# A change to a kernel

A Trainium2 kernel in raw Bass. Each change is traced through the code before it is run; then its result is given, and at the end why.

## The inputs

From the reference program:

~~~python
D_MODEL = 1024
BATCH = 1
SEQ = 512
DEPTH = 1
CHUNK = 64
QBLOCK = 128
PEER_BLOCK = 128
D_MIX = D_MODEL
SSD_WIDTH = D_MIX // 2
SSD_HEAD_DIM = 64
SSD_HEADS = SSD_WIDTH // SSD_HEAD_DIM
SSD_GROUPS = 2
SSD_HPG = SSD_HEADS // SSD_GROUPS
SSD_STATE = 128
SSD_CONV = 4
SSD_CONV_CH = SSD_WIDTH + 2 * SSD_GROUPS * SSD_STATE
DIFF_WIDTH = D_MIX - SSD_WIDTH
DIFF_HEAD_DIM = 64
DIFF_HEADS = DIFF_WIDTH // (2 * DIFF_HEAD_DIM)
ROPE_THETA = 10000.0
IN_WIDTH = SSD_WIDTH + SSD_CONV_CH + SSD_HEADS + 3 * DIFF_WIDTH
PEER_HEADS = 8
PEER_NKEYS = 128
PEER_EXPERTS = PEER_NKEYS * PEER_NKEYS
PEER_TOPK = 16
PEER_QDIM = 256
PEER_HALF = PEER_QDIM // 2
PLE_DIM = 256
EPS = 1e-6
kernel_name = "hybrid_ssd_diffattn_peer_block"
~~~

The reference program's inputs, by name, type and shape:

~~~text
x: float32 [1, 512, 1024]
p: float32 [1, 1, 512, 256]
positions: int32 [1, 512]
norm_mix_g: float32 [1, 1024]
w_in: float32 [1, 1024, 3080]
conv_w: float32 [1, 4, 1024]
conv_b: float32 [1, 1024]
dt_bias: float32 [1, 8]
a_log: float32 [1, 8]
d_skip: float32 [1, 8]
ssd_norm_g: float32 [1, 512]
q_norm_g: float32 [1, 64]
k_norm_g: float32 [1, 64]
lam_vecs: float32 [1, 4, 64]
diff_norm_g: float32 [1, 128]
w_out: float32 [1, 1024, 1024]
norm_ffn_g: float32 [1, 1024]
peer_wq: float32 [1, 1024, 2048]
peer_k1: float32 [1, 128, 128]
peer_k2: float32 [1, 128, 128]
peer_u: float32 [1, 16384, 1024]
peer_v: float32 [1, 16384, 1024]
ple_proj: float32 [1, 256, 1024]
ple_norm_g: float32 [1, 1024]
ple_gate_norm_g: float32 [1, 1024]
ple_gate_w: float32 [1, 1024, 1024]
~~~

## The kernel

This version passes the check below. Parts that the changes do not touch are left out, as marked.

~~~python
import math
from contextlib import ExitStack
import numpy as np
import concourse.bass as bass
from concourse import mybir
F32 = mybir.dt.float32
F32R = mybir.dt.float32r
I32 = mybir.dt.int32
U32 = mybir.dt.uint32
ALU = mybir.AluOpType
ACT = mybir.ActivationFunctionType
AX = mybir.AxisListType
P = 128
T = 512
D = 1024
TB = T // P
DC = D // P
HD = 64
SSD_H, SSD_G, SSD_N, SSD_W = 8, 2, 128, 512
HPG = SSD_H // SSD_G
TAPS = 4
DIFF_H = 4
CHUNK = 64
XBC_C = 1024 // P
PH, NK, TOPK = 8, 128, 16
LISTS = 2 * PH
PAIRS = PH * TOPK
ROW_LEN = [TOPK // (i + 1) for i in range(TOPK)]
CAND = sum(ROW_LEN)
LONG_ROWS = sum(n > 1 for n in ROW_LEN)
# ... lines 31 to 34 left out
LOWEST = -3.0e38
# ... lines 36 to 40 left out
K_ID, K_TRI, K_NEG, K_IOTA, K_URO, K_NRO, K_INV = 0, 128, 256, 384, 512, 640, 704
K_END = 736
R_DTB, R_ALOG, R_DSK, R_QG, R_KG, R_LAM, R_DG, R_SG = 0, 8, 16, 24, 88, 152, 408, 536
R_END = 1048
C_MIX, C_FFN, C_GATE, C_CW, C_CB = 0, 8, 16, 24, 56
C_END = 64
UR = 4
GT = 32
STEP_TOK = 8
# ... lines 50 to 52 left out
DT = T - P
U_RING = 4
DOTS_1, DOTS_T, DOTS_J = 3, 16, 12
DOT_AT = (1, 2, 3, 4, 5, 6, 8, 9, 11, 12, 14, 16, 17, 19, 20, 22)
def reached(eng, sem, value):
    if not (isinstance(value, int) and value <= 0):
        eng.wait_ge(sem, value)
class Line:
    def __init__(self, eng, sem):
        self.eng, self.sem, self.count, self.last = eng, sem, {}, None
    def did(self, ins, sem=None):
        sem = sem or self.sem
        n = self.count[id(sem)] = self.count.get(id(sem), 0) + 1
        ins.then_inc(sem, 1)
        self.last = (sem, n)
    def settle(self):
        self.eng.wait_ge(*self.last)
def col(ap, i):
    return ap[:, i:i + 1]
def spread_last(ap, n):
    return ap.unsqueeze(len(ap.shape)).to_broadcast([*ap.shape, n])
# ... lines 74 to 82 left out
class Weights:
# ... lines 84 to 86 left out
        self.raw = sb(f"{tag}_w_raw", [P, 2, DC, self.WIDTH])
        self.hi = sb(f"{tag}_w_hi", [P, 2, DC, self.WIDTH], F32R)
        self.lo = sb(f"{tag}_w_lo", [P, 2, DC, self.WIDTH], F32R)
        self.loaded, self.hi_ready, self.lo_ready, self.used = (
            [new_sem(f"{tag}_w_{n}{i}") for i in range(2)] for n in ("loaded", "hi_ready", "lo_ready", "used"))
# ... lines 92 to 95 left out
    def cut(self, pool):
# ... lines 97 to 108 left out
def product(pe, out, left, right, made=None):
# ... lines 110 to 113 left out
        pe.matmul(out, left(0, d), right(0, d), start=(d == 0), stop=False)
        pe.matmul(out, left(0, d), right(1, d), start=False, stop=False)
        last = pe.matmul(out, left(1, d), right(0, d), start=False, stop=(d == n_blocks - 1))
    return last
def turn_blocks(pe, bank, name, made, per_block, src, ident):
    outs = [bank.take(pe, name, c) for c in range(DC)]
# ... lines 120 to 160 left out
class Banks:
    def __init__(self, psum, tiles, sems, done):
        self.psum, self.sems, self.done = psum, sems, done
# ... lines 164 to 166 left out
    def at(self, *name):
# ... lines 168 to 177 left out
def mixer(nc, shared, io):
# ... lines 179 to 182 left out
    with ExitStack() as ctx:
# ... lines 184 to 193 left out
        psum = ctx.enter_context(nc.psum_tensor("m_psum", [P, 8, 512], F32))
        bank = Banks(psum, mixer_tiles(), sem, sem["pe_tile"])
# ... lines 196 to 199 left out
        rows = sb("m_rows", [P, R_END])
# ... lines 201 to 213 left out
        posf = sb("m_posf", [P, TB])
# ... lines 215 to 234 left out
        ident = con[:, K_ID:K_ID + P]
# ... lines 236 to 246 left out
        def _(sp):
# ... lines 248 to 251 left out
            sp.dma_start(rows[:, :], io["rows"]).then_inc(sem["const_loaded"], 16)
# ... lines 253 to 262 left out
        def _(pool):
# ... lines 264 to 269 left out
        def _(pe):
# ... lines 271 to 311 left out
            for t in range(TB):
                tok = slice(t * P, (t + 1) * P)
# ... lines 314 to 349 left out
                if t == 1:
                    pe.wait_ge(sem["qk_ready"], 4 * TB)
                    for i in range(2 * DIFF_H):
                        out = bank.take(pe, "qkT", i)
                        which, hh = i // DIFF_H, i % DIFF_H
# ... lines 355 to 359 left out
            for i in range(len(units) + 2):
                if i < len(units):
                    b, hh = units[i]
# ... lines 363 to 369 left out
                if 0 <= i - 1 < len(units):
                    b, hh = units[i - 1]
# ... lines 372 to 376 left out
                if 0 <= i - 2:
                    b, hh = units[i - 2]
# ... lines 379 to 392 left out
        def _(act):
            me = Line(act, sem["act_line"])
# ... lines 395 to 421 left out
            for i in range(2 * TB):
                src = bank.filled(act, "v", i)[:, 0:256]
                half, t = i // TB, i % TB
# ... lines 425 to 435 left out
            for t in range(TB):
                act.wait_ge(sem["ncs_ready"], t + 1)
                me.did(act.activation(dts[:, X_ECS, t, :], dts[:, X_NCS, t, :], ACT.Exp, scale=-1.0), sem["ecs_ready"])
                for g in range(SSD_G):
# ... lines 440 to 445 left out
                    for r in range(HPG):
                        hh = g * HPG + r
# ... lines 448 to 460 left out
            for i in range(len(units) + 2):
                if i < len(units):
                    b, hh = units[i]
# ... lines 464 to 471 left out
                if 0 <= i - 1 < len(units):
                    b, hh = units[i - 1]
# ... lines 474 to 478 left out
                if 0 <= i - 2:
                    b, hh = units[i - 2]
# ... lines 481 to 488 left out
        def _(dve):
            me = Line(dve, sem["dve_line"])
            def step(ins, s=None):
                me.did(ins, s)
                me.settle()
# ... lines 494 to 542 left out
            DT = lambda i: dts[:, i, :, :]
# ... lines 544 to 564 left out
            for i in range(4 * TB):
                w, half, t = i // (2 * TB), i // TB % 2, i % TB
# ... lines 567 to 570 left out
                two = lambda ap: ap.rearrange("p (h two r) -> p h two r", two=2, r=32)
                ra, rb = ropeA[:, i % 2, 0:256], ropeB[:, i % 2, 0:256]
                q4, a4, b4 = two(src), two(ra), two(rb)
# ... lines 574 to 625 left out
            for i, (b, hh) in enumerate(units):
# ... lines 627 to 638 left out
                step(dve.scalar_tensor_tensor(attn[:, i % 2, 0:kend], prob[:, i % 2, 1, 0:kend], rd[:, 7:8], attn[:, i % 2, 0:kend],
                                              ALU.mult, ALU.add), sem["attn_ready"])
# ... lines 641 to 650 left out
            step(dve.tensor_scalar(msq[:, 8:24], ssq[:, 8:24], 1.0 / P, EPS, ALU.mult, ALU.add), sem["fin_ms"])
# ... lines 652 to 654 left out
            for t in range(TB):
# ... lines 656 to 659 left out
                for hh in range(DIFF_H):
                    me.did(dve.scalar_tensor_tensor(mix[:, t, SSD_W + hh * P:SSD_W + (hh + 1) * P], qn[:, t, 0, hh * P:(hh + 1) * P],
                                                    col(rstdq, 8 + 4 * t + hh), rows[:, R_DG:R_DG + P], ALU.mult, ALU.mult),
                           sem["mix_ready"] if hh == DIFF_H - 1 else None)
            for c in range(DC):
                dve.wait_ge(sem["high_ready"], DC + c + 1)
                me.did(dve.tensor_tensor(nT_lo[:, c, :], bank.at("yT", c), nT_hi[:, c, :].bitcast(F32), ALU.subtract), sem["nT_ready"])
            dve.wait_ge(sem["x_again"], 16 * TB)
            for n in range(4):
                for t in range(TB):
                    src = bank.filled(dve, "h", n * TB + t)[:, 0:256]
                    hv = h[:, t, n * 256:(n + 1) * 256]
                    me.did(dve.tensor_tensor(hv, hv, src, ALU.add), sem["h_ready"])
    new_sem.free()
def retrieval(nc, shared, io, h_dram):
    h, con, cols, hn_hi, hn_lo, scores = (shared[k] for k in ("h", "con", "cols", "hn_hi", "hn_lo", "scores"))
    new_sem = Semaphores(nc)
    with ExitStack() as ctx:
# ... lines 678 to 681 left out
        psum = ctx.enter_context(nc.psum_tensor("r_psum", [P, 8, 512], F32))
# ... lines 683 to 685 left out
        bank = Banks(psum, tiles, sem, sem["pe_tile"])
        weights = Weights(sb, new_sem, "r", LISTS // 2)
# ... lines 688 to 693 left out
        ident = con[:, K_ID:K_ID + P]
# ... lines 695 to 697 left out
        def _(sp):
# ... lines 699 to 706 left out
        def _(pool):
            weights.cut(pool)
        @block.tensor
        def _(pe):
            turn_blocks(pe, bank, "nT", sem["xn_ready"], 1, lambda t, c: xn(t)[:, c * P:(c + 1) * P], ident)
# ... lines 712 to 720 left out
            pe.wait_ge(sem["qT_ready"], LISTS)
# ... lines 722 to 728 left out
        def _(act):
            me = Line(act, sem["act_line"])
            for t in range(TB // 2):
                me.did(act.activation(xn(t), h[:, t, :], ACT.Square, accum_out=col(ss, t)), sem["sumsq_ready"])
            act.wait_ge(sem["ms_ready"], 1)
            me.did(act.activation(root, ms, ACT.Sqrt), sem["root_ready"])
            for c in range(DC):
                src = bank.filled(act, "nT", c)
                me.did(act.activation(hn_hi[:, c, :], src, ACT.Copy, scale=col(cols, C_FFN + c)), sem["high_ready"])
            act.wait_ge(sem["row_ready"], 1)
            for f in range(LISTS):
                src = bank.filled(act, "q", f)
                me.did(act.copy(qx[:, f, :], src), sem["qT_ready"])
        @block.vector
        def _(dve):
            me = Line(dve, sem["dve_line"])
            for t in range(TB // 2, TB):
                me.did(dve.tensor_tensor_reduce(xn(t), h[:, t, :], h[:, t, :], 1.0, 0.0, ALU.mult, ALU.add, col(ss, t)), sem["sumsq_ready"])
            dve.wait_ge(sem["sumsq_ready"], TB)
            me.did(dve.tensor_scalar(ms, ss, 1.0 / D, EPS, ALU.mult, ALU.add), sem["ms_ready"])
# ... lines 749 to 751 left out
            for t in range(TB):
                me.did(dve.tensor_scalar(xn(t), h[:, t, :], col(rstd, t), None, ALU.mult), sem["xn_ready"])
# ... lines 754 to 759 left out
            me.settle()
            me.did(dve.tensor_tensor(h[:, TB - 1, :], xn(0), gain[:, :], ALU.mult), sem["row_ready"])
            for i in range(TB * LISTS // 4):
                src = bank.filled(dve, "s", i)
                me.did(dve.tensor_copy(scores[:, i // 4, (i % 4) * 4:(i % 4) * 4 + 4, :], src.rearrange("p (l k) -> p l k", k=NK)),
                       sem["scores_ready"])
    new_sem.free()
def experts(nc, shared, io, act_dram, gate_dram, h_dram):
# ... lines 768 to 774 stand in the diff
    LOOP_C = LOOP_A + 8 * n_body
    OUTS = 2 * (TB - 1)
    new_sem = Semaphores(nc)
    with ExitStack() as ctx:
        sb = lambda n, s, d=F32: ctx.enter_context(nc.sbuf_tensor(n, s, d))
        S = lambda n: new_sem("s_" + n)
        ring = lambda n, k: [S(f"{n}{i}") for i in range(k)]
        tile_loaded, hi_ready, lo_ready, tile_used, act_ready, act_stored = (
            ring(n, UR) for n in ("tile_loaded", "hi_ready", "lo_ready", "tile_used", "act_ready", "act_stored"))
        spread_ready, gates_summed, gates_copied = (ring(n, 2) for n in ("spread_ready", "gates_summed", "gates_copied"))
# ... lines 785 to 799 stand in the diff
        hi = sb("s_hi", [P, UR, D], F32R)
        lo = sb("s_lo", [P, UR, D], F32R)
        acts = sb("s_acts", [P, UR, DT])
        w_hi = sb("s_whi", [P, 2, UR, DT], F32R)
        w_lo = sb("s_wlo", [P, 2, UR, DT], F32R)
        gtile = sb("s_gtile", [P, 2, NK, GT])
# ... lines 806 to 828 stand in the diff
        u_row = sb("s_u_row", [P, PAIRS], U32)
        v_row = sb("s_v_row", [P, PAIRS], U32)
        w0 = sb("s_w0", [P, PAIRS])
        dots = sb("s_dots", [P, PAIRS])
        dot_slot = sb("s_dot_slot", [P, 24])
        besti = sb("s_besti", [P, LISTS, TOPK], U32)
        pos = sb("s_pos", [P, PH, TOPK], U32)
        found = sb("s_found", [P, TB, 3, PAIRS])
        zsum = sb("s_zsum", [P, 2, TB * PH])
        v_rows = io["v_t"].rearrange("i p d -> (i p) d")
        ident, iota = con[:, K_ID:K_ID + P], con[:, K_IOTA:K_IOTA + P]
        block = ctx.enter_context(nc.Block())
        @block.sync
        def _(sp):
            def store_acts(step, s, turn):
                sp.wait_ge(act_ready[s], turn)
                sp.dma_start(act_dram[step], acts[:, s, :]).then_inc(act_stored[s], 16)
            def load_values(g):
                for s in range(UR):
                    sp.wait_ge(lo_ready[s], g + turns)
                    sp.dma_start(raw[:, s, :], io["v_t"][g * UR + s]).then_inc(tile_loaded[s], 16)
                    if isinstance(g, int) and g == 0:
                        store_acts(n_steps - UR + s, s, turns)
            def load_weights(g, par, used):
                reached(sp, wlo_ready[par], used)
                sp.dma_start(a_in[:, par, :, :], act_dram[bass.ds(g * UR, UR)].rearrange("i p t -> p i t")).then_inc(in_loaded[par], 16)
                sp.dma_start(g_in[:, par, :, :, :], gate_dram[:, :, bass.ds(g * UR, UR), :].rearrange("g p i t -> p g i t")).then_inc(in_loaded[par], 16)
            for s in range(UR):
                sp.dma_start(raw[:, s, :], io["u_t"][s]).then_inc(tile_loaded[s], 16)
            with sp.Fori(1, turns) as it:
                for s in range(UR):
                    sp.wait_ge(lo_ready[s], it)
                    sp.dma_start(raw[:, s, :], io["u_t"][it * UR + s]).then_inc(tile_loaded[s], 16)
                    store_acts(it * UR + (s - UR), s, it)
            for tile in range(2):
                sp.wait_ge(gates_stored[tile], 16 * n_body)
# ... lines 865 to 869 left out
            for s in range(UR):
                sp.wait_ge(act_stored[s], 16 * turns)
            sp.wait_ge(dots_ready, 1)
            sp.dma_start(h[:, 0, :], h_dram[0]).then_inc(h0_loaded, 16)
# ... lines 874 to 882 left out
        def _(pool):
            pair_no = 0
            def low_part(n):
                s, it = n % UR, n // UR
                pool.wait_ge(hi_ready[s], it + 1)
                reached(pool, tile_used[s], it)
                pool.tensor_tensor(lo[:, s, :], raw[:, s, :], hi[:, s, :].bitcast(F32), ALU.subtract).then_inc(lo_ready[s], 1)
            def gather():
# ... lines 891 to 895 left out
                pool.indirect_dma_start(rows[s], None, io["u_rows"], bass.IndirectOffsetOnAxis(ap=u_row[:, c:c + 1], axis=0),
                                        bounds_check=NK * NK - 1).then_inc(row_loaded[s], 16)
                pair_no += 1
            def due(n):
                in_a, in_b = DOTS_1 + (TB - 1) * DOTS_T, DOTS_J * n_body
                for start, end, before, count in ((FIRST_GATHER, EXP_AT, 0, in_a), (LOOP_A, LOOP_C, in_a, in_b),
                                                  (LOOP_C, n_steps, in_a + in_b, PAIRS - in_a - in_b)):
                    if n < end:
                        return before + max(0, min(count, (n - start + 3) * count // (end - start)))
            for n in range(n_steps):
                low_part(n)
                while pair_no < due(n):
# ... lines 908 to 915 stand in the diff
                reached(pool, vrow_added[k], g)
                pool.indirect_dma_start(vrows[:, k, :], None, v_rows, bass.IndirectOffsetOnAxis(ap=v_row[:, n:n + 1], axis=0),
                                        bounds_check=NK * NK - 1).then_inc(vrow_loaded[k], 16)
        @block.tensor
# ... lines 920 to 929 stand in the diff
                score(0, s)
            with pe.Fori(1, TURN_AT // UR) as it:
                for s in range(UR):
                    score(it, s)
# ... lines 934 to 940 stand in the diff
                    score(it, s)
            def spread_and_score(j):
# ... lines 943 to 953 stand in the diff
                spread_and_score(j)
            with pe.Fori(LOOP_C // UR, turns) as it:
                for s in range(UR):
                    score(it, s)
            def sum_values(g, par, turn, first=False, final=False):
                pe.wait_ge(wlo_ready[par], turn)
                for s in range(UR):
                    pe.wait_ge(lo_ready[s], g + (turns + 1))
                    for o in range(OUTS):
                        t, half = o // 2, o % 2
                        for m, (ww, vv) in enumerate(((w_hi, hi), (w_hi, lo), (w_lo, hi))):
# ... lines 965 to 973 stand in the diff
            with pe.Fori(1, turns // 2 - 1) as i:
                sum_values(2 * i, 0, i + 1)
                sum_values(2 * i + 1, 1, i + 1)
            sum_values(turns - 2, 0, turns // 2)
            sum_values(turns - 1, 1, turns // 2, final=True)
        @block.scalar
        def _(act):
            def split(it, s):
                act.wait_ge(tile_loaded[s], 16 * it + 16)
                reached(act, tile_used[s], it)
                reached(act, lo_ready[s], it)
                act.copy(hi[:, s, :], raw[:, s, :]).then_inc(hi_ready[s], 1)
# ... lines 986 to 992 stand in the diff
                split((s + 2) // UR, (s + 2) % UR)
                gelu(0, s)
            with act.Fori(1, EXP_AT // UR) as it:
                for s in range(UR):
                    split(it + (s + 2) // UR, (s + 2) % UR)
                    gelu(it, s)
            act.wait_ge(dve_line, TB * OPS)
            act.activation(found[:, :, 2, :], found[:, :, 2, :], ACT.Exp).then_inc(exp_ready, 1)
            with act.Fori(EXP_AT // UR, LOOP_A // UR) as it:
                for s in range(UR):
                    split(it + (s + 2) // UR, (s + 2) % UR)
# ... lines 1004 to 1021 stand in the diff
                steps(j)
            with act.Fori(LOOP_C // UR, turns) as it:
                for s in range(UR):
                    split(it + (s + 2) // UR, (s + 2) % UR)
                    gelu(it, s)
            def high_weights(par, turn, used):
                reached(act, tile_used[UR - 1], used)
                act.wait_ge(wg_ready[par], turn)
                act.copy(w_hi[:, par, :, :], a_in[:, par, :, :]).then_inc(whi_ready[par], 1)
# ... lines 1031 to 1035 left out
                    split(g + (turns + 1), 0)
                    split(g + (turns + 1), 1)
            high_weights(0, 1, 0)
            act.wait_ge(dots_ready, 1)
            act.activation(w0[:, :], dots[:, :], ACT.Gelu).then_inc(w0_gelu, 1)
            high_values(0, 1, 1)
            with act.Fori(1, turns // 2) as i:
                high_values(2 * i - 1, 0, i + 1)
                high_values(2 * i, 1, i + 1)
# ... lines 1045 to 1054 stand in the diff
                n_waits = 0
                def wait():
# ... lines 1057 to 1063 stand in the diff
                did(dve.tensor_copy(s_cur[:, :, :], scores[:, t, :, :]))
                wait()
                for l in range(LISTS):
                    did(dve.max(best[:, l, 0:8], s_cur[:, l, :]))
                wait()
                for l in range(LISTS):
                    did(dve.max_index(besti[:, l, 0:8], best[:, l, 0:8], s_cur[:, l, :]))
                wait()
                for l in range(LISTS):
                    did(dve.match_replace(s_cur[:, l, :], best[:, l, 0:8], s_cur[:, l, :], LOWEST))
                wait()
                for l in range(LISTS):
                    did(dve.max(best[:, l, 8:16], s_cur[:, l, :]))
                wait()
                for l in range(LISTS):
# ... lines 1079 to 1111 stand in the diff
                                      top[:, :, 0:1].to_broadcast([P, PH, TOPK]), ALU.subtract))
                wait()
                for half in range(2):
                    hs = slice(4 * half, 4 * half + 4)
                    io50 = iota[:, 0:CAND].unsqueeze(1).unsqueeze(1).to_broadcast([P, 4, TOPK, CAND])
                    did(dve.tensor_tensor(match, io50, spread_last(posf[:, hs, :], CAND), ALU.is_equal))
                    wait()
                    did(dve.tensor_tensor(match, match, cid[:, hs, :].unsqueeze(2).to_broadcast([P, 4, TOPK, CAND]), ALU.mult))
                    wait()
                    did(dve.tensor_reduce(posf[:, hs, :], match, AX.X, ALU.add))
                    wait()
                did(dve.tensor_copy(idi[:, 0, :], posf[:, :, :].rearrange("p h k -> p (h k)")))
                wait()
                did(dve.tensor_scalar(idi[:, 1, :], idi[:, 0, :], 7, None, ALU.arith_shift_right))
                did(dve.tensor_scalar(idi[:, 2, :], idi[:, 0, :], NK - 1, None, ALU.bitwise_and))
                wait()
                did(dve.tensor_copy(found[:, t, 0:2, :], idi[:, 1:3, :]))
                wait()
                if n_dots:
                    dve.wait_ge(dotted[(DOTS_1 + n_dots - 1) % U_RING], DOTS_T // U_RING * (t - 1) + (DOTS_1 + n_dots - 1) // U_RING + 1)
                    did(dve.tensor_copy(dots[:, bass.ds(t * DOTS_T + (DOTS_1 - DOTS_T), DOTS_T)], dot_slot[:, 0:DOTS_T]))
                else:
                    did(dve.memset(dots[:, :], 0.0))
                wait()
                assert me.count[id(dve_line)] == OPS, me.count[id(dve_line)]
            retrieve(0, 0)
            dve.tensor_copy(u_row[:, :], idi[:, 0, :]).then_inc(rows_known, 1)
# ... lines 1139 to 1145 stand in the diff
            with dve.Fori(1, TB) as t:
                retrieve(t, DOTS_T)
            done = TB * OPS
            def step(ins):
                nonlocal done
                ins.then_inc(dve_line, 1)
                done += 1
                dve.wait_ge(dve_line, done)
            c0 = DOTS_1 + (TB - 1) * DOTS_T
            dve.wait_ge(exp_ready, 1)
            e3 = found[:, :, 2, :].rearrange("p t (h k) -> p t h k", h=PH)
            z2 = zsum[:, :, :].rearrange("p a (t h) -> p a t h", t=TB)
            step(dve.tensor_reduce(z2[:, 0, :, :], e3, AX.X, ALU.add))
# ... lines 1159 to 1192 stand in the diff
                dve.tensor_tensor(a4, a4, g_in[:, par, :, :, :].rearrange("p g i t -> p i g t"), ALU.mult).then_inc(wg_ready[par], 1)
            def low_weights(par, turn):
                dve.wait_ge(whi_ready[par], turn)
                dve.tensor_tensor(w_lo[:, par, :, :], a_in[:, par, :, :], w_hi[:, par, :, :].bitcast(F32), ALU.subtract).then_inc(wlo_ready[par], 1)
            first_ones = PAIRS - c0 - 3
# ... lines 1198 to 1206 stand in the diff
            def add_row(g, k):
                dve.wait_ge(vrow_loaded[k], 16 * g + 16)
                if k:
# ... lines 1210 to 1232 stand in the diff
                hv = h[:, 1 + o // 2, (o % 2) * 512:(o % 2) * 512 + 512]
                dve.tensor_tensor(hv, hv, outs[o], ALU.add).then_inc(h_added, 1)
    new_sem.free()
def embedding(nc, shared, io, out):
    h, con, cols = (shared[k] for k in ("h", "con", "cols"))
    PC = PLE // P
    new_sem = Semaphores(nc)
    with ExitStack() as ctx:
# ... lines 1241 to 1244 left out
        psum = ctx.enter_context(nc.psum_tensor("e_psum", [P, 8, 512], F32))
# ... lines 1246 to 1249 left out
        bank = Banks(psum, tiles, sem, sem["pe_tile"])
# ... lines 1251 to 1263 left out
        ident = con[:, K_ID:K_ID + P]
        block = ctx.enter_context(nc.Block())
        @block.sync
        def _(sp):
# ... lines 1268 to 1272 left out
            for half in range(2):
                for t in range(TB):
                    sp.wait_ge(sem["added"], (2 * half + 1) * TB + t + 1)
# ... lines 1276 to 1279 left out
        def _(pool):
            weights.cut(pool)
        @block.tensor
        def _(pe):
# ... lines 1284 to 1291 left out
            for i in range(2 * TB):
                t, half = i // 2, i % 2
# ... lines 1294 to 1297 left out
            turn_blocks(pe, bank, "nT", sem["xn_ready"], 1, lambda t, c: xn[:, t, c * P:(c + 1) * P], ident)
# ... lines 1299 to 1307 left out
        def _(act):
            me = Line(act, sem["act_line"])
# ... lines 1310 to 1313 left out
            for c in range(PC):
                src = bank.filled(act, "pT", c)
                me.did(act.copy(pT[:, c, :], src), sem["pT_ready"])
            for i in range(2 * TB):
                t, half = i // 2, i % 2
                src = bank.filled(act, "e", i)
                me.did(act.copy(e[:, t, half * 512:(half + 1) * 512], src), sem["e_ready"])
# ... lines 1321 to 1324 left out
            for c in range(DC):
                src = bank.filled(act, "nT", c)
                me.did(act.activation(nT_hi[:, c, :], src, ACT.Copy, scale=col(cols, C_GATE + c)), sem["high_ready"])
# ... lines 1328 to 1331 left out
        def _(dve):
            me = Line(dve, sem["dve_line"])
            def step(ins, s=None):
                me.did(ins, s)
                me.settle()
            for t in range(TB // 2, TB):
                me.did(dve.tensor_tensor_reduce(xn[:, t, :], h[:, t, :], h[:, t, :], 1.0, 0.0, ALU.mult, ALU.add, st[:, 0, t:t + 1]), sem["sumsq_ready"])
            dve.wait_ge(sem["sumsq_ready"], TB)
            step(dve.tensor_scalar(st[:, 1, 0:TB], st[:, 0, 0:TB], 1.0 / D, EPS, ALU.mult, ALU.add), sem["ms_ready"])
# ... lines 1341 to 1346 left out
            step(dve.tensor_scalar(st[:, 5, 0:TB], st[:, 7, 0:TB], 1.0 / D, EPS, ALU.mult, ALU.add), sem["ms_ready"])
# ... lines 1348 to 1396 left out
def kernel(**inputs):
# ... lines 1398 to 1402 left out
    z0, x0, t0, q0 = 0, SSD_W, SSD_W + 1024, SSD_W + 1024 + SSD_H
    cut = [w_in[:, x0:x0 + 1024], w_in[:, q0:q0 + 512], w_in[:, q0 + 1024:q0 + 1536], w_in[:, q0 + 512:q0 + 1024], w_in[:, z0:z0 + 512]]
# ... lines 1405 to 1433 left out
~~~

## The check

Each version is built for the chip and then run in the instruction-level simulator with its race detector on. The run must end, and the outputs must be finite and agree with the reference within bounds. A version can fail by a data race, a semaphore race, a deadlock, NaN or inf, wrong values, a read of memory that it has not written, or a refusal by the build. The simulator fills memory that was never written with NaN and refuses most reads of bytes that still belong to an earlier tile.

## Change 1, to the kernel above

~~~diff
--- before.py
+++ after.py
@@ -768,7 +768,7 @@
     con, hn_hi, hn_lo, scores, h = (shared[k] for k in ("con", "hn_hi", "hn_lo", "scores", "h"))
     hn_row = h[:, TB - 1, :]
     WAITS = 25
-    OPS = 1 + 5 * LISTS + 2 + 2 * (LONG_ROWS + 1) + 5 * PH + 2 + 6 + 4 + WAITS
+    OPS = 1 + 5 * LISTS + 3 + 2 * (LONG_ROWS + 1) + 5 * PH + 2 + 6 + 4 + WAITS
     n_steps = NK
     turns = n_steps // UR
     n_body = DT // (8 * STEP_TOK)
@@ -785,15 +785,19 @@
         gates_stored = ring("gates_stored", 2)
         row_loaded, dotted = ring("row_loaded", U_RING), ring("dotted", U_RING)
         rows_known, dots_ready, w0_gelu = S("rows_known"), S("dots_ready"), S("w0_gelu")
-        dve_line, act_line = S("dve_line"), S("act_line")
-        exp_ready, found_ready, turned, turned_copied = (
-            S(n) for n in ("exp_ready", "found_ready", "turned", "turned_copied"))
+        dve_line, hn_copied = S("dve_line"), S("hn_copied")
+        exp_ready, found_ready, turned = (S(n) for n in ("exp_ready", "found_ready", "turned"))
         in_loaded, wg_ready, whi_ready, wlo_ready = (ring(n, 2) for n in ("in_loaded", "wg_ready", "whi_ready", "wlo_ready"))
         vrow_loaded, vrow_added = ring("vrow_loaded", UR), ring("vrow_added", UR)
         h0_loaded, h_loaded, h_added = S("h0_loaded"), S("h_loaded"), S("h_added")
-        psU = ctx.enter_context(nc.psum_tensor("s_psU", [P, UR, 512], F32))
-        psG = ctx.enter_context(nc.psum_tensor("s_psG", [P, 2, 2, 4, P], F32))
-        outs = [psG[:, o // 2, o % 2, :, :].rearrange("p a b -> p (a b)") for o in range(4)] + [psU[:, o, :] for o in range(OUTS - 4)]
+        psum = ctx.enter_context(nc.psum_tensor("s_psum", [P, 8, 512], F32))
+        psU = psum[:, 0:2, 0:DT]
+        psG = psum[:, 2:4, :].rearrange("p a (n k) -> p a n k", k=P)
+        hn_dot = psum[:, 4:6, :].rearrange("p a n -> p (a n)")
+        def turned_block(tile, j):
+            i = 3 * tile + j
+            return psum[:, 6 + i // 4, (i % 4) * P:(i % 4 + 1) * P] if i < 8 else psum[:, 0, DT:512]
+        outs = [psum[:, o, :] for o in (2, 3, 6, 7, 0, 1)]
         more_rows = sb("s_more_rows", [P, U_RING - (TB - 1), D])
         rows = [h[:, s, :] for s in range(TB - 1)] + [more_rows[:, s, :] for s in range(U_RING - (TB - 1))]
         raw = sb("s_raw", [P, UR, D])
@@ -806,23 +810,27 @@
         work = gtile[:, :, :, :].rearrange("p a i t -> p a (i t)")
         match = work[:, 0, 0:4 * TOPK * CAND].rearrange("p (h k c) -> p h k c", h=4, k=TOPK)
         after_match = work[:, 0, 4 * TOPK * CAND:]
-        top, posf = (after_match[:, i * PAIRS:(i + 1) * PAIRS].rearrange("p (h k) -> p h k", h=PH) for i in range(2))
+        top = after_match[:, 0:PAIRS].rearrange("p (h k) -> p h k", h=PH)
         idi = after_match[:, 2 * PAIRS:5 * PAIRS].rearrange("p (j n) -> p j n", j=3).bitcast(I32)
         cut = {}
         at = 0
-        for name, n in (("s_cur", LISTS * NK), ("best", LISTS * TOPK), ("bestf", LISTS * TOPK), ("cand", 2 * PH * CAND), ("cid", PH * CAND)):
+        for name, n in (("s_cur", LISTS * NK), ("best", LISTS * TOPK), ("bestf", LISTS * TOPK)):
             cut[name] = work[:, 1, at:at + n]
             at += n
+        for name, bank, at_col, n in (("left", 2, 0, PAIRS), ("leftf", 2, PAIRS, PAIRS), ("cand0", 3, 0, PH * CAND),
+                                      ("cand1", 6, 0, PH * CAND), ("cid", 7, 0, PH * CAND), ("posf", 1, DT, PAIRS)):
+            cut[name] = psum[:, bank, at_col:at_col + n]
         assert at <= NK * GT and 4 * TOPK * CAND + 5 * PAIRS <= NK * GT
+        assert PAIRS * 2 <= 512 and PH * CAND <= 512 and PAIRS <= 512 - DT
         s_cur = cut["s_cur"].rearrange("p (l k) -> p l k", l=LISTS)
         best, bestf = (cut[n].rearrange("p (l k) -> p l k", l=LISTS) for n in ("best", "bestf"))
-        cand = cut["cand"].rearrange("p (a h c) -> p a h c", a=2, h=PH)
+        cand = [cut[f"cand{a}"].rearrange("p (h c) -> p h c", h=PH) for a in range(2)]
         cid = cut["cid"].rearrange("p (h c) -> p h c", h=PH)
+        posf, left, leftf = (cut[n].rearrange("p (h k) -> p h k", h=PH) for n in ("posf", "left", "leftf"))
         vrows = work[:, 0, :].rearrange("p (k d) -> p k d", k=UR)
         flat = scores[:, :, :, :].rearrange("p t l k -> p (t l k)")
         n_hot = 4 * STEP_TOK * P
         onehot = flat[:, 0:n_hot].rearrange("p (a b n k) -> p a b n k", a=2, b=2, k=P)
-        pair = flat[:, n_hot:n_hot + 3 * DT].rearrange("p (j t) -> p j t", j=3)
         a_in = flat[:, 0:2 * UR * DT].rearrange("p (a i t) -> p a i t", a=2, i=UR)
         g_in = flat[:, 2 * UR * DT:4 * UR * DT].rearrange("p (a g i t) -> p a g i t", a=2, i=UR, t=GT)
         hold = sb("s_hold", [P, 1])
@@ -908,8 +916,9 @@
                     gather()
             assert pair_no == PAIRS
             for n in range(n_steps):
-                low_part(n_steps + n)
                 k, g = n % UR, n // UR
+                if k < UR - 1:
+                    low_part(n_steps + n)
                 if n == 0:
                     for tile in range(2):
                         pool.wait_ge(gates_stored[tile], 16 * n_body)
@@ -920,10 +929,10 @@
         def _(pe):
             def score(it, s):
                 pe.wait_ge(lo_ready[s], it + 1)
-                reached(pe, act_ready[s], it)
+                reached(pe, act_ready[(s + 2) % UR], it + (1 if s >= 2 else 0))
                 for d in range(DC):
                     for n, (uu, hh) in enumerate(((hi, hn_hi), (hi, hn_lo), (lo, hn_hi))):
-                        last = pe.matmul(psU[:, s, 0:DT], uu[:, s, d * P:(d + 1) * P], hh[:, d, P:T],
+                        last = pe.matmul(psU[:, s % 2, :], uu[:, s, d * P:(d + 1) * P], hh[:, d, P:T],
                                          start=(n == 0 and d == 0), stop=(n == 2 and d == DC - 1))
                 last.then_inc(tile_used[s], 1)
             for s in range(UR):
@@ -934,7 +943,7 @@
             pe.wait_ge(found_ready, 1)
             for j in range(3):
                 for t in range(1, TB):
-                    last = pe.transpose(psG[:, j // 2, j % 2, t - 1, :], found[:, t, j, :], ident)
+                    last = pe.transpose(turned_block(t - 1, j), found[:, t, j, :], ident)
             last.then_inc(turned, 1)
             with pe.Fori(TURN_AT // UR, LOOP_A // UR) as it:
                 for s in range(UR):
@@ -943,11 +952,12 @@
                 for k in range(8):
                     par = k % 2
                     pe.wait_ge(spread_ready[par], 4 * j + k // 2 + 1)
-                    reached(pe, gates_copied[par], 4 * j + k // 2)
-                    for n in range(STEP_TOK):
-                        last = pe.matmul(psG[:, par, n // 4, n % 4, :], onehot[:, par, 0, n, :], onehot[:, par, 1, n, :],
-                                         start=True, stop=True)
-                    last.then_inc(gates_summed[par], 1)
+                    for half in range(2):
+                        reached(pe, gates_copied[half], 8 * j + k)
+                        for n in range(4):
+                            last = pe.matmul(psG[:, half, n, :], onehot[:, par, 0, 4 * half + n, :], onehot[:, par, 1, 4 * half + n, :],
+                                             start=True, stop=True)
+                        last.then_inc(gates_summed[half], 1)
                     score(2 * j + (LOOP_A // UR + k // UR), k % UR)
             spread_and_score(0)
             with pe.Fori(1, n_body) as j:
@@ -965,9 +975,9 @@
                             last = pe.matmul(outs[o], ww[:, par, s, t * P:(t + 1) * P], vv[:, s, half * 512:(half + 1) * 512],
                                              start=(first and s == 0 and m == 0), stop=(final and s == UR - 1 and m == 2))
                     last.then_inc(tile_used[s], 1)
-            for par in range(2):
-                pe.wait_ge(gates_copied[par], 4 * n_body)
-            for s in range(OUTS - 4):
+            for half in range(2):
+                pe.wait_ge(gates_copied[half], 8 * n_body)
+            for s in range(UR - 2, UR):
                 pe.wait_ge(act_ready[s], turns)
             sum_values(0, 0, 1, first=True)
             sum_values(1, 1, 1)
@@ -986,7 +996,7 @@
             def gelu(it, s):
                 act.wait_ge(tile_used[s], it + 1)
                 reached(act, act_stored[s], 16 * it)
-                act.activation(acts[:, s, :], psU[:, s, 0:DT], ACT.Gelu).then_inc(act_ready[s], 1)
+                act.activation(acts[:, s, :], psU[:, s % 2, :], ACT.Gelu).then_inc(act_ready[s], 1)
             split(0, 0)
             split(0, 1)
             for s in range(UR):
@@ -1004,18 +1014,17 @@
                     gelu(it, s)
             def steps(j):
                 for k in range(8):
-                    par, tile = k % 2, k // 4
+                    tile = k // 4
                     split(2 * j + (LOOP_A // UR + (k + 2) // UR), (k + 2) % UR)
-                    act.wait_ge(gates_summed[par], 4 * j + k // 2 + 1)
                     if k % 4 == 0:
                         reached(act, gates_stored[tile], 16 * j)
                     for half in range(2):
+                        act.wait_ge(gates_summed[half], 8 * j + k + 1)
                         t0 = (k % 4) * STEP_TOK + half * 4
-                        ins = act.copy(gtile[:, tile, :, t0:t0 + 4].rearrange("p i t -> p t i"), psG[:, par, half, :, :])
-                        ins.then_inc(gates_copied[par] if half else act_line, 1)
+                        act.copy(gtile[:, tile, :, t0:t0 + 4].rearrange("p i t -> p t i"), psG[:, half, :, :]).then_inc(gates_copied[half], 1)
                     gelu(2 * j + (LOOP_A // UR + k // UR), k % UR)
                     if k % 4 == 3:
-                        act.wait_ge(gates_copied[1], 4 * j + k // 2 + 1)
+                        act.wait_ge(gates_copied[1], 8 * j + k + 1)
                         act.dma_start(gate_dram[2 * j + tile], gtile[:, tile, :, :]).then_inc(gates_stored[tile], 16)
             steps(0)
             with act.Fori(1, n_body) as j:
@@ -1045,10 +1054,12 @@
             high_values(turns - 1, 0, 0, final=True)
         @block.vector
         def _(dve):
-            def dot(s, rounds, k):
+            def dot(s, rounds, into):
                 dve.wait_ge(row_loaded[s], 16 * rounds)
-                dve.tensor_tensor_reduce(rows[s], rows[s], hn_row, 1.0, 0.0, ALU.mult, ALU.add, col(dot_slot, k))\
+                dve.tensor_tensor_reduce(rows[s], rows[s], hn_dot, 1.0, 0.0, ALU.mult, ALU.add, into)\
                     .then_inc(dotted[s], 1)
+            dve.tensor_copy(hn_dot, hn_row).then_inc(hn_copied, 1)
+            dve.wait_ge(hn_copied, 1)
             def retrieve(t, n_dots):
                 me = Line(dve, dve_line)
                 did = me.did
@@ -1057,7 +1068,7 @@
                     nonlocal n_waits
                     if n_dots and n_waits in DOT_AT:
                         k = DOT_AT.index(n_waits)
-                        dot((DOTS_1 + k) % U_RING, DOTS_T // U_RING * (t - 1) + (DOTS_1 + k) // U_RING + 1, k)
+                        dot((DOTS_1 + k) % U_RING, DOTS_T // U_RING * (t - 1) + (DOTS_1 + k) // U_RING + 1, col(dot_slot, k))
                     n_waits += 1
                     dve.wait_ge(dve_line, me.count[id(dve_line)] + t * OPS)
                     did(dve.memset(hold[:, :], 0.0))
@@ -1079,33 +1090,34 @@
                     did(dve.max_index(besti[:, l, 8:16], best[:, l, 8:16], s_cur[:, l, :]))
                 wait()
                 did(dve.tensor_copy(bestf[:, :, :], besti[:, :, :]))
+                did(dve.tensor_copy(left, best[:, :, :].rearrange("p (h two) k -> p h two k", two=2)[:, :, 0, :]))
                 wait()
                 b4 = best[:, :, :].rearrange("p (h two) k -> p h two k", two=2)
                 i4 = bestf[:, :, :].rearrange("p (h two) k -> p h two k", two=2)
-                did(dve.tensor_scalar(i4[:, :, 0, :], i4[:, :, 0, :], float(NK), None, ALU.mult))
-                wait()
-                for out, src in ((cand[:, 0, :, :], b4), (cid, i4)):
+                did(dve.tensor_scalar(leftf, i4[:, :, 0, :], float(NK), None, ALU.mult))
+                wait()
+                for out, src, rows_of in ((cand[0], b4, left), (cid, i4, leftf)):
                     at = 0
                     for i in range(LONG_ROWS):
                         n = ROW_LEN[i]
-                        did(dve.tensor_tensor(out[:, :, at:at + n], src[:, :, 1, 0:n], src[:, :, 0, i:i + 1].to_broadcast([P, PH, n]), ALU.add))
+                        did(dve.tensor_tensor(out[:, :, at:at + n], src[:, :, 1, 0:n], rows_of[:, :, i:i + 1].to_broadcast([P, PH, n]), ALU.add))
                         at += n
-                    did(dve.tensor_tensor(out[:, :, at:CAND], src[:, :, 0, LONG_ROWS:TOPK],
+                    did(dve.tensor_tensor(out[:, :, at:CAND], rows_of[:, :, LONG_ROWS:TOPK],
                                           src[:, :, 1, 0:1].to_broadcast([P, PH, TOPK - LONG_ROWS]), ALU.add))
                 wait()
                 for hh in range(PH):
-                    did(dve.max(top[:, hh, 0:8], cand[:, 0, hh, :]))
+                    did(dve.max(top[:, hh, 0:8], cand[0][:, hh, :]))
                 wait()
                 for hh in range(PH):
-                    did(dve.max_index(pos[:, hh, 0:8], top[:, hh, 0:8], cand[:, 0, hh, :]))
+                    did(dve.max_index(pos[:, hh, 0:8], top[:, hh, 0:8], cand[0][:, hh, :]))
                 for hh in range(PH):
-                    did(dve.match_replace(cand[:, 1, hh, :], top[:, hh, 0:8], cand[:, 0, hh, :], LOWEST))
+                    did(dve.match_replace(cand[1][:, hh, :], top[:, hh, 0:8], cand[0][:, hh, :], LOWEST))
                 wait()
                 for hh in range(PH):
-                    did(dve.max(top[:, hh, 8:16], cand[:, 1, hh, :]))
+                    did(dve.max(top[:, hh, 8:16], cand[1][:, hh, :]))
                 wait()
                 for hh in range(PH):
-                    did(dve.max_index(pos[:, hh, 8:16], top[:, hh, 8:16], cand[:, 1, hh, :]))
+                    did(dve.max_index(pos[:, hh, 8:16], top[:, hh, 8:16], cand[1][:, hh, :]))
                 wait()
                 did(dve.tensor_copy(posf[:, :, :], pos[:, :, :]))
                 did(dve.tensor_tensor(found[:, t, 2, :].rearrange("p (h k) -> p h k", h=PH), top[:, :, :],
@@ -1139,7 +1151,7 @@
             dve.scalar_tensor_tensor(v_row[:, :], found[:, 0, 1, :], float(NK), found[:, 0, 0, :], ALU.mult, ALU.add).then_inc(rows_known, 1)
             dve.wait_ge(rows_known, 2)
             for k in range(DOTS_1):
-                dot(k % U_RING, 1, k)
+                dot(k % U_RING, 1, col(dot_slot, k))
             dve.wait_ge(dotted[(DOTS_1 - 1) % U_RING], 1)
             dve.tensor_copy(dots[:, 0:DOTS_1], dot_slot[:, 0:DOTS_1]).then_inc(rows_known, 1)
             dve.wait_ge(rows_known, 3)
@@ -1159,34 +1171,21 @@
             step(dve.reciprocal(zsum[:, 1, :], zsum[:, 0, :]))
             dve.tensor_tensor(e3, e3, spread_last(z2[:, 1, :, :], TOPK), ALU.mult).then_inc(found_ready, 1)
             dve.wait_ge(turned, 1)
-            for j in range(3):
-                ins = dve.tensor_copy(pair[:, j, :], psG[:, j // 2, j % 2, 0:TB - 1, :].rearrange("p a b -> p (a b)"))
-                ins.then_inc(turned_copied, 1)
-            dve.wait_ge(turned_copied, 3)
             iota3 = iota.unsqueeze(1).to_broadcast([P, STEP_TOK, P])
-            def spread(j):
-                n = 0
-                for k in range(8):
-                    par = k % 2
-                    tok = lambda a: spread_last(pair[:, a, bass.ds(j * (8 * STEP_TOK) + k * STEP_TOK, STEP_TOK)], P)
-                    reached(dve, gates_summed[par], 4 * j + k // 2)
-                    first = dve.tensor_tensor(onehot[:, par, 0, :, :], iota3, tok(0), ALU.is_equal)
-                    first.then_inc(dve_line, 1)
-                    dve.wait_ge(dve_line, 17 * j + (done + 2 * k + 1))
-                    dve.tensor_tensor(onehot[:, par, 0, :, :], onehot[:, par, 0, :, :], tok(2), ALU.mult).then_inc(dve_line, 1)
-                    dve.tensor_tensor(onehot[:, par, 1, :, :], iota3, tok(1), ALU.is_equal).then_inc(spread_ready[par], 1)
-                    for _ in range(2 - par):
-                        c = c0 + n
-                        dot(c % U_RING, DOTS_J // U_RING * j + c // U_RING + 1, n)
-                        n += 1
-                dve.wait_ge(dotted[c % U_RING], DOTS_J // U_RING * j + c // U_RING + 1)
-                dve.tensor_copy(dots[:, bass.ds(j * DOTS_J + c0, DOTS_J)], dot_slot[:, 0:DOTS_J]).then_inc(dve_line, 1)
-            spread(0)
-            with dve.Fori(1, n_body) as j:
-                spread(j)
-            done += 17 * n_body
-            dve.wait_ge(dve_line, done)
+            c = c0
+            for step_no in range(8 * n_body):
+                par, t0 = step_no % 2, step_no * STEP_TOK
+                tok = lambda j: spread_last(turned_block(t0 // P, j)[:, t0 % P:t0 % P + STEP_TOK], P)
+                reached(dve, gates_summed[1], step_no - 1)
+                step(dve.tensor_tensor(onehot[:, par, 0, :, :], iota3, tok(0), ALU.is_equal))
+                dve.tensor_tensor(onehot[:, par, 0, :, :], onehot[:, par, 0, :, :], tok(2), ALU.mult).then_inc(dve_line, 1)
+                done += 1
+                dve.tensor_tensor(onehot[:, par, 1, :, :], iota3, tok(1), ALU.is_equal).then_inc(spread_ready[par], 1)
+                for _ in range(2 - par):
+                    dot(c % U_RING, c // U_RING + 1, col(dots, c))
+                    c += 1
             c0 += DOTS_J * n_body
+            assert c == c0
             def weights(par, turn):
                 dve.wait_ge(in_loaded[par], 32 * turn)
                 a4 = a_in[:, par, :, :].rearrange("p i (g t) -> p i g t", t=GT)
@@ -1198,9 +1197,10 @@
             for c in range(c0, PAIRS):
                 if c == c0 + first_ones:
                     weights(0, 1)
-                dot(c % U_RING, c // U_RING + 1, c - c0)
-            dve.wait_ge(dotted[(PAIRS - 1) % U_RING], (PAIRS - 1) // U_RING + 1)
-            dve.tensor_copy(dots[:, c0:PAIRS], dot_slot[:, 0:PAIRS - c0]).then_inc(dots_ready, 1)
+                dot(c % U_RING, c // U_RING + 1, col(dots, c))
+            for s in range(U_RING):
+                dve.wait_ge(dotted[s], PAIRS // U_RING)
+            dve.memset(hold[:, :], 0.0).then_inc(dots_ready, 1)
             low_weights(0, 1)
             dve.wait_ge(w0_gelu, 1)
             step(dve.tensor_tensor(w0[:, :], w0[:, :], found[:, 0, 2, :], ALU.mult))
@@ -1210,23 +1210,33 @@
                     dve.wait_ge(vrow_added[k - 1], g + 1)
                 else:
                     reached(dve, vrow_added[UR - 1], g)
-                dve.scalar_tensor_tensor(h[:, 0, :], vrows[:, k, :], w0[:, bass.ds(g * UR + k, 1)], h[:, 0, :], ALU.mult, ALU.add)\
-                    .then_inc(vrow_added[k], 1)
+                w = w0[:, bass.ds(g * UR + k, 1)]
+                if isinstance(g, int) and g + k == 0:
+                    dve.tensor_scalar(hn_dot, vrows[:, k, :], w, None, ALU.mult).then_inc(vrow_added[k], 1)
+                else:
+                    dve.scalar_tensor_tensor(hn_dot, vrows[:, k, :], w, hn_dot, ALU.mult, ALU.add).then_inc(vrow_added[k], 1)
+            def low_values(g):
+                dve.wait_ge(hi_ready[UR - 1], g + (turns + 1))
+                dve.wait_ge(tile_used[UR - 1], g + turns)
+                dve.tensor_tensor(lo[:, UR - 1, :], raw[:, UR - 1, :], hi[:, UR - 1, :].bitcast(F32), ALU.subtract).then_inc(lo_ready[UR - 1], 1)
             def group(g, par, turn, final=False):
                 if not final:
                     weights(par, turn)
                 add_row(g, 0)
+                low_values(g)
                 add_row(g, 1)
                 if not final:
                     low_weights(par, turn)
                 add_row(g, 2)
                 add_row(g, 3)
-            dve.wait_ge(h0_loaded, 16)
             group(0, 1, 1)
             with dve.Fori(1, turns // 2) as i:
                 group(2 * i - 1, 0, i + 1)
                 group(2 * i, 1, i + 1)
             group(turns - 1, 0, 0, final=True)
+            dve.wait_ge(h0_loaded, 16)
+            dve.wait_ge(vrow_added[UR - 1], turns)
+            dve.tensor_tensor(h[:, 0, :], h[:, 0, :], hn_dot, ALU.add).then_inc(h_added, 1)
             dve.wait_ge(tile_used[UR - 1], 2 * turns)
             dve.wait_ge(h_loaded, 16 * (TB - 1))
             for o in range(OUTS):
~~~

### Trace

1. Hunks in order.
- `OPS` gains 1.
- PSUM becomes one tensor of 8 banks. psU is banks 0-1, columns 0:384. psG is 2-3 and `hn_dot` 4-5. Turned blocks 0-7 are in 6-7, and block 8 is in bank 0, columns 384:512. `outs` are banks 2, 3, 6, 7, 0, 1.
- `left`/`leftf` go to bank 2, `cand0` to 3, `cand1` to 6, `cid` to 7, `posf` to bank 1 columns 384:512. `pair` goes away.
- Pool leaves `low_part` for slot 3 in the second phase.
- `score`/`gelu` use `s % 2` with a new wait. Transposes go to `turned_block`.
- Gates are counted per half. The waits before `sum_values` change.
- DVE: copy to `hn_dot`, `dot(..., into)`, new retrieve operands, unrolled spread, a memset for `dots_ready`, values accumulated in `hn_dot`, `low_values`, and a final add to h.

2. `OPS`: the old body has a `bestf` copy and a scaling, 2. The new one adds the `left` copy, 3. `leftf` replaces the in-place scaling. `WAITS` remains 25 and the change neither adds nor drops a `wait()` in the body, so the count assertion holds.

3. Does any DVE instruction take two PSUM tensor inputs? The Trainium skill's PSUM page says the second would read as zeros. `cand[0]` is b4 (SBUF) plus `left`. `cid` is i4 (SBUF) plus `leftf`, and the tail add is again one of each. `match_replace` and `max_index` take top (SBUF) and cand. The match steps take iota or match with one PSUM operand. `dot` takes rows and `hn_dot`; `add_row` takes vrows and `hn_dot`. All PSUM writes are fp32. One PSUM input each.

4. Ring of two score banks. score(0,0) and (0,1) need nothing. score(0,2) waits `act_ready[0]` >= 1, score(0,3) waits `act_ready[1]` >= 1, and score(1,0) waits `act_ready[2]` >= 1. A middle trip, score(16,2), waits `act_ready[0]` >= 17. The previous user of each bank is the step two back, so the bytes are protected. ACT issues split(2), gelu(0), and gelu(0) needs only score(0), so there is no cycle. Before `sum_values`, `for s in range(UR - 2, UR)` waits for the last readers of banks 0 and 1.

5. Gates. PE at step n waits `gates_copied[half]` >= n and ACT waits `gates_summed[half]` >= n+1; the last is 48 = 8*n_body. Onehot at step n reuses n-2's buffer. The wait `gates_summed[1]` >= n-1 is met after step n-2's second half, and PE finishes matmuls in program order. n = 2 waits 1 and n = 47 waits 46. PE fills bank 2 while ACT copies bank 3, which are different banks. Closed.

6. Spread counters and dots. `step` raises `done` by one and waits. The multiply raises it once more, and the next step's wait covers it. Dots per eight steps are 2+1 four times, 12, over 6 bodies 72, agreeing with `DOTS_J * n_body`. At the end each `dotted[s]` waits 32 = 128/4 before the memset raises `dots_ready`, so ACT's read of `dots` is ordered.

7. `hn_dot`: written by the first copy, waited through `hn_copied`. All dots are finished before add_row(0,0) overwrites it with `tensor_scalar`. The first row writes without reading, and later rows wait on `vrow_added`. The final add waits `h0_loaded` and `vrow_added[3]` >= 32. No unwritten byte is read.

8. Does `low_values` race on `lo_ready[3]`? DVE first waits `tile_used[3]` >= 32, which PE reaches only after Pool's 32 increments. Then g = 0 makes 33, which PE waits for as g + 33. Raw and hi are ordered by `hi_ready[3]`. Could it lock? sum_values(g) needs low_values(g), which needs sum_values(g-1). Group g needs `weights` for g+1 first, whose loads sit in sync lines left out, so their place relative to `load_values` cannot be settled here. No cycle shows in the printed lines.

9. `outs` in banks 6 and 7 overwrite turned blocks. PE's final `spread_ready` waits come after DVE's reads of them, since each step's tok(0) to tok(2) reads precede the `spread_ready` increment. Closed.

10. Which banks are touched by two engines at once? `posf` is bank 1, columns 384:512. DVE runs `did(dve.tensor_copy(posf[:, :, :], pos[:, :, :]))`, then two `is_equal` reads, two reduces into it and the copy to `idi`, for t = 0..3. During the same period PE runs `with pe.Fori(1, TURN_AT // UR)` with `pe.matmul(psU[:, s % 2, :], ...)`, so s = 1 and s = 3 write bank 1 on all partitions. ACT's gelu of those slots reads bank 1 as well.

11. Does something order them? `score` waits `lo_ready` and `act_ready`, raised in this phase by Pool and ACT. DVE waits `dve_line`, and row and dot semaphores for its interleaved dots. PE waits `found_ready` only after the TURN_AT scores. Nothing separates a `posf` access from a score in bank 1. The bytes are disjoint (columns 0:384 against 384:512), but the Trainium skill's PSUM page says two engines collide on one bank and quadrant even at disjoint columns, and that the guard must be by bank. The old `posf` was in SBUF, so this is new.

12. The same holds for turned block 8. `tok` for steps 32 to 47 reads `psum[:, 0, 384:512]` by DVE while PE scores s = 0 and 2 into bank 0 and ACT gelus it. The transpose into it also waits only `found_ready`, while ACT may still be reading bank 0 for slot 2.

13. Weighing: byte-level ordering, counts and operand rules close. The unguarded shared banks 0 and 1 do not. The `posf` traffic against odd scores comes first, with many repeats across long matmul groups, so overlap is nearly certain. What remains open is whether the detector judges by bank or only by bytes; by the rule stated, a PSUM bank conflict is the forecast.

Verdict before the run: it fails with a data race (chance of passing: 40 in 100).

### Result

The version failed with a data race.

~~~text
PsumBankConflict: PSUM bank conflict (core 0): DVE WRITE(s_psum) and the earlier PE WRITE(s_psum) both use PSUM bank 1, partitions 0-31, and nothing orders them: the earlier instruction is PE instruction #2371 and engine DVE is only synchronized with PE instructions through #2236.
Prior Instruction I-6601 :  PE Matmult out=[dt.float32@s_psum_set+512:[[4096, 128], [1, 384]]] in=[dt.float32r@hn_hi_set+2176:[[4096, 128], [1, 384]], dt.float32r@s_lo_set+1536:[[4096, 128], [1, 128]]] start_tensor_calc=False stop_tensor_calc=False tile_size=(128, 128) tile_position=(0, 0) 
Current Instruction I-8687 : DVE TensorCopy out=[dt.float32@s_psum_set+896:[[4096, 128], [1, 128]]] in=[dt.uint32@s_pos_set:[[128, 128], [1, 128]]]  update:S[s_dve_line]++1
~~~

## Trying a fix

Steps 10 and 11 found it: the DVE copy at `s_psum` offset 896 is `posf`, bank 1 column 384, and the PE matmul at offset 512 is an odd score in bank 1. Step 12's block 8 in bank 0 is the same slip and is moved too.

~~~diff
--- before.py
+++ after.py
@@ -797,5 +797,5 @@
         def turned_block(tile, j):
             i = 3 * tile + j
-            return psum[:, 6 + i // 4, (i % 4) * P:(i % 4 + 1) * P] if i < 8 else psum[:, 0, DT:512]
+            return psum[:, 6 + i // 4, (i % 4) * P:(i % 4 + 1) * P] if i < 8 else psum[:, 2, 0:P]
         outs = [psum[:, o, :] for o in (2, 3, 6, 7, 0, 1)]
         more_rows = sb("s_more_rows", [P, U_RING - (TB - 1), D])
@@ -819,8 +819,8 @@
             at += n
         for name, bank, at_col, n in (("left", 2, 0, PAIRS), ("leftf", 2, PAIRS, PAIRS), ("cand0", 3, 0, PH * CAND),
-                                      ("cand1", 6, 0, PH * CAND), ("cid", 7, 0, PH * CAND), ("posf", 1, DT, PAIRS)):
+                                      ("cand1", 6, 0, PH * CAND), ("cid", 7, 0, PH * CAND), ("posf", 2, 2 * PAIRS, PAIRS)):
             cut[name] = psum[:, bank, at_col:at_col + n]
         assert at <= NK * GT and 4 * TOPK * CAND + 5 * PAIRS <= NK * GT
-        assert PAIRS * 2 <= 512 and PH * CAND <= 512 and PAIRS <= 512 - DT
+        assert PAIRS * 3 <= 512 and PH * CAND <= 512
         s_cur = cut["s_cur"].rearrange("p (l k) -> p l k", l=LISTS)
         best, bestf = (cut[n].rearrange("p (l k) -> p l k", l=LISTS) for n in ("best", "bestf"))
@@ -832,4 +832,5 @@
         n_hot = 4 * STEP_TOK * P
         onehot = flat[:, 0:n_hot].rearrange("p (a b n k) -> p a b n k", a=2, b=2, k=P)
+        last_turned = flat[:, 4 * UR * DT:4 * UR * DT + P]
         a_in = flat[:, 0:2 * UR * DT].rearrange("p (a i t) -> p a i t", a=2, i=UR)
         g_in = flat[:, 2 * UR * DT:4 * UR * DT].rearrange("p (a g i t) -> p a g i t", a=2, i=UR, t=GT)
@@ -1172,9 +1173,10 @@
             dve.tensor_tensor(e3, e3, spread_last(z2[:, 1, :, :], TOPK), ALU.mult).then_inc(found_ready, 1)
             dve.wait_ge(turned, 1)
+            step(dve.tensor_copy(last_turned, turned_block(2, 2)))
             iota3 = iota.unsqueeze(1).to_broadcast([P, STEP_TOK, P])
             c = c0
             for step_no in range(8 * n_body):
                 par, t0 = step_no % 2, step_no * STEP_TOK
-                tok = lambda j: spread_last(turned_block(t0 // P, j)[:, t0 % P:t0 % P + STEP_TOK], P)
+                tok = lambda j: spread_last((last_turned if (t0 // P, j) == (2, 2) else turned_block(t0 // P, j))[:, t0 % P:t0 % P + STEP_TOK], P)
                 reached(dve, gates_summed[1], step_no - 1)
                 step(dve.tensor_tensor(onehot[:, par, 0, :, :], iota3, tok(0), ALU.is_equal))
~~~

`posf` takes bank 2 columns 256:384, which PE leaves alone until `found_ready`. Block 8 is transposed into bank 2 and copied to `flat` columns 6144:6272 before any `spread_ready`, so gates overwrite it safely. `step` counts the copy, and the columns lie past `onehot`, `a_in` and `g_in`, within 8192. The remaining risk is a deadlock between `low_values` and the left-out sync loads, or another fault that the first one hid. Chance of passing: 80 in 100.

The patched version passed the check.

The run confirms that the message is gone and that every wait closes in the simulator, including those of `low_values` that the forecast left open; it was not run on a chip. The patch cures the fault by parting the banks and adds no wait between engines. It gives up reading block 8 straight from PSUM: DVE copies it once into `flat` and waits. No run tested the `posf` and block 8 edits apart.

## Why change 1 failed

The deciding rule goes by bank and partitions, not by bytes. The message states it, and so does the Trainium skill's PSUM page. Before the change `posf` was in SBUF and the turned blocks shared no bank with scores. By that page an overlap in time on a chip raises `PSUM_COLLISION`, with wrong reads or dropped writes; not run.

The trace in hindsight. Steps 10 and 11 decided it. Step 10 holds. Step 11 holds for the reported pair, but its "Nothing separates a `posf` access from a score in bank 1" is too wide. For t = 1 to 3, DVE's interleaved dots wait `row_loaded`, and Pool issues those gathers after `low_part`, whose wait on `tile_used` counts earlier scores. Those scores are ordered before the `posf` accesses that follow the dots; the later scores are not, so the fault remains. The result settles step 13's doubt: the detector judges by bank. The second sharing, step 12's block 8 in bank 0, was not reached by the first run. The patched version has neither, so its pass does not show what the detector would have said of block 8 alone. Step 8 rested on left-out sync lines. `low_values` is unchanged in the patched version, which passed, so no lock occurs there in the simulator.

To carry over. When a change packs small PSUM data into the unused columns of a bank that matmuls still write, list each engine's accesses by bank and quadrant. For every two accesses by different engines to the same bank and quadrant, find a wait, a chain of waits or a barrier that orders them, or move one to another bank or quadrant, since disjoint columns do not protect them.
